# A change to a kernel

A Trainium2 kernel in raw Bass. Each change is traced through the code before it is run; then its result is given, and at the end why.

## The inputs

From the reference program:

~~~python
D_MODEL = 2048
BATCH = 1
SEQ = 256
DEPTH = 2
CHUNK = 64
Q_BLOCK = 128
N_A = DEPTH // 2
N_B = DEPTH - N_A
RWKV_HEAD = 64
RWKV_HEADS = D_MODEL // RWKV_HEAD
DECAY_LORA = max(32, int(round(1.8 * D_MODEL ** 0.5 / 32)) * 32)
AAA_LORA = max(32, int(round(1.8 * D_MODEL ** 0.5 / 32)) * 32)
GN_EPS = 64e-5
DIFF_HEADS = D_MODEL // 256
DIFF_HEAD_DIM = D_MODEL // DIFF_HEADS // 2
SUBLN_EPS = 1e-5
DEEPNORM_ALPHA = (2.0 * DEPTH) ** 0.25
DEEPNORM_BETA = (8.0 * DEPTH) ** -0.25
LN_EPS = 1e-5
DEPTH_2 = 1
N_META = 16
POOL_WIDTH = D_MODEL // 2
POOL_WINDOWS = (2, 4, 8, 16)
N_POOL_GROUPS = len(POOL_WINDOWS)
POOL_GROUP_DIM = POOL_WIDTH // N_POOL_GROUPS
CONV_WIDTH = D_MODEL // 2
CONV_KERNEL = 31
D_FF = 4 * D_MODEL
IN_COLS = POOL_WIDTH + 2 * CONV_WIDTH + 2 * D_MODEL
RMS_EPS = 1e-6
_drawn_inputs = setup_inputs
def setup_inputs(seed=0):
    out = dict(first_inputs(seed))
    for name, value in second_inputs(seed + 1).items():
        if name != "x":
            out[name + "_2"] = value
    return out
def setup_inputs(seed=0):
    import zlib
    import numpy as np
    out = dict(_drawn_inputs(seed))
    spreads = {}
    factors = {'a_mu_lora': 5.28,
     'a_w1': 8.0,
     'a_w2': 8.0,
     'a_k_k': 7.893,
     'a_k_a': 5.662,
     'a_gn_g': 5.921,
     'a_gn_b': 22.965,
     'b_lambda': 8.0,
     'b_subln_g': 7.82,
     'ln_b': 3.906,
     'b_dw_2': 3.358,
     'conv_ln_b_2': 6.52}
    for name, (base, spread) in spreads.items():
        noise = np.random.default_rng([zlib.crc32(name.encode()), seed]).standard_normal(out[name].shape)
        drawn = base * np.exp(spread * noise) if base else spread * noise
        out[name] = __import__('jax').numpy.asarray(drawn.astype(out[name].dtype))
    for name, factor in factors.items():
        out[name] = (out[name] * factor).astype(out[name].dtype)
    return out
~~~

## The kernel

This version passes the check below. Parts that the changes do not touch are left out, as marked.

~~~python
from contextlib import ExitStack
import numpy as np
import concourse.bass as bass
from concourse import mybir
F32 = mybir.dt.float32
F32R = mybir.dt.float32r
ALU = mybir.AluOpType
ACT = mybir.ActivationFunctionType
AX = mybir.AxisListType
P = 128
T = 256
C = 2048
KT = C // P
# ... lines 14 to 16 left out
META = 16
TM = T + META
FF = 4 * C
RING = 4
SLABS = 8
# ... lines 22 to 25 left out
DH = 128
# ... lines 27 to 53 left out
VECTORS = {"mu_r": 16, "mu_k": 16, "mu_v": 16, "mu_g": 16, "mu_w": 16, "mu_a": 16, "w0": 16, "a0": 16, "k_k": 16,
# ... lines 55 to 68 left out
    def do(self, ins, sig=None):
        sig = sig or self.own
        ins.then_inc(sig.sem, 1)
        sig.n += 1
        self.past.append((sig.sem, sig.n))
    def prev(self, back=1):
        self.eng.wait_ge(*self.past[-back])
def program(nc, ins, out):
    ctx = ExitStack()
    with ctx:
        def sb(name, shape, dt=F32):
            return ctx.enter_context(nc.sbuf_tensor(name, shape, dt))
        def sem(name):
            return ctx.enter_context(nc.semaphore(name))
# ... lines 83 to 87 left out
        M = sb("M", [P, KT, N])
# ... lines 89 to 92 left out
        with nc.sbuf_tensor("act_hi", [P, KT, TM], F32R) as ahi, nc.sbuf_tensor("act_lo", [P, KT, TM], F32R) as alo:
            pass
        work = sb("work", [P, 2 * KT * TM])
        with nc.sbuf_tensor("regions_r", [P, 7, 4096], F32R) as RR:
            pass
        R = sb("regions", [P, 7, 4096])
        ps = ctx.enter_context(nc.psum_tensor("ps", [P, 8, 512], F32))
# ... lines 100 to 106 left out
        def bank(b, n=1):
            return ps[:, b, :] if n == 1 else ps[:, b:b + n, :].rearrange("p b n -> p (b n)")
        raw_loaded = [sem(f"raw_loaded{q}") for q in range(RING)]
        hi_ready, lo_ready, slab_used = sem("hi_ready"), sem("lo_ready"), sem("slab_used")
# ... lines 111 to 117 stand in the diff
            xh_ready n_hi q4_ready th_ready acc_act
            acc_dve extra_loaded meta_loaded grp_loaded lam_ready lam_exp lam_done sc_mm
            sc_read sc_ready e_ready at_ready att_mm attT_ready o_mm ostd_ready on_ready ot_mm ot_ready zb_ready
# ... lines 121 to 123 left out
        S = {n: sem(n) for n in names}
        block = ctx.enter_context(nc.Block())
        G0 = {}
        g_at = 0
        for name, n in (("k", 4), ("r", 4), ("v", 4), ("g", 4), ("wout", 4), ("ks", 4), ("vs", 4), ("q", 4), ("gb", 4), ("bout", 4),
                        ("cv", 4), ("pool", 2), ("gates", 8), ("pc", 4), ("wo", 4), ("up0", 8), ("down0", 8), ("up1", 8),
                        ("down1", 8)):
            G0[name] = g_at
            g_at += n
        GROUPS = g_at
# ... lines 134 to 140 stand in the diff
        ACC_ACT = {"ks": 4, "vs": 8, "q": 12, "gb": 16, "cv": 20, "pool": 24, "gates": 26, "wo": 34, "up0": 38, "up1": 46}
        ACC_DVE = {"wout": 0, "bout": 3, "pc": 6, "down0": 10, "down1": 14}
# ... lines 143 to 154 stand in the diff
        xk = R[:, 1, :].rearrange("p (k t) -> p k t", k=KT)
        KR = R[:, 2:4, :].rearrange("p a n -> p (a n)").rearrange("p (j a t) -> p j a t", j=KT, a=2)
        by_two = lambda t_, n: t_.rearrange("p (i c a t) -> p i c a t", i=n, c=4, a=2)
# ... lines 158 to 175 left out
        H = R[:, 4, :].rearrange("p (k t) -> p k t", k=KT)
        xre = R[:, 5, :].rearrange("p (k t) -> p k t", k=KT)
        r6 = lambda at, n: R[:, 6, at:at + n]
        fold_acc, fold_tmp, cmean, accQ, accS = (r6(256, 512), r6(768, 512), r6(1280, T), r6(1536, T),
                                                        r6(1792, T))
        sq1 = [r6(2048 + T * i, T) for i in range(4)]
        sqq, r2 = (r6(3072, 1024), M[:].rearrange("p k n -> p (k n)")), r6(0, T)
        dsum, lnrow = r6(0, T), r6(128, P)
        dg = r6(768, 512).rearrange("p (b a t) -> p b a t", b=2, a=2)
        mean2, msq2, var2, std2, rstd2, nb2 = (small[:, 240 + 2 * i:242 + 2 * i] for i in range(6))
        q4, q4sq = small[:, 252:254], small[:, 254:256]
        lnc = lambda n: lnv[:, 16 * n:16 * n + 16]
        LN_G, LN_B, POST, GG, BG, GP = (0, 1), (2, 3), 4, 5, 6, 7
# ... lines 189 to 225 left out
        qT, kT, gbT = four_k(0), four_k(1), four_k(3)
        vS = R[:, 2, :].rearrange("p (b n) -> p b n", b=2)
        a5 = lambda at, n: R[:, 5, at:at + n]
        sc = a5(0, 768).rearrange("p (m k) -> p m k", m=2)
        es = a5(768, 768).rearrange("p (m k) -> p m k", m=2)
# ... lines 231 to 236 stand in the diff
        ssr = sm(32, 8).rearrange("p (b c) -> p b c", b=2)
        rsm, rstd_, rrstd, mss, mstd, mrstd = sm(40, 2), sm(42, 2), sm(44, 2), sm(46, 1), sm(47, 1), sm(48, 1)
        junk = M[:].rearrange("p k n -> p (k n)")
        rowsB = R[:, 2, :].rearrange("p (a n) -> p a n", a=2)
        vN, x2g, yg, ygg = (four_k(r) for r in (5, 2, 3, 5))
# ... lines 242 to 244 left out
        PAD = TAPS - 1 - META
# ... lines 246 to 249 left out
        cmean, crstd = R[:, 2, 3328:3584], R[:, 2, 3584:3840]
# ... lines 251 to 268 left out
        def split_hi(act, G, q):
            act.wait_ge(raw_loaded[q % RING], 16 * (2 * G + 1 + q // RING))
            if not (isinstance(G, int) and G == 0 and q < RING):
                act.wait_ge(slab_used, SLABS * G + q - RING + 1)
            nc.scalar.activation(whi[:, q % RING], wraw[:, q % RING], ACT.Copy).then_inc(hi_ready, 1)
        def split_lo(dve, G, q):
            dve.wait_ge(hi_ready, SLABS * G + q + 1)
            nc.vector.tensor_tensor(wlo[:, q % RING], wraw[:, q % RING], whi[:, q % RING].bitcast(F32),
                                    ALU.subtract).then_inc(lo_ready, 1)
        def group_slabs(eng, split, G, hook=None, slabs=SLABS, start=0):
            for u in range(start, slabs):
                g, q = (G, RING + u) if u < RING else (G + 1, u - RING)
                if not isinstance(g, int) or g < GROUPS:
                    split(eng, g, q)
                if hook:
                    hook(u)
# ... lines 285 to 384 left out
        def _(pe):
            mm = nc.tensor.matmul
# ... lines 387 to 392 left out
            def ws_group(G, outs, n, xh, xl, x_ready=None, hook=None, half_hook=None, slabs=SLABS):
                for q in range(slabs):
                    pe.wait_ge(lo_ready, SLABS * G + q + 1)
                    for kk in range(2):
                        if x_ready:
                            pe.wait_ge(S["xs_ready"], x_ready(2 * q + kk))
                        for b in range(4):
                            c = slice(b * P, (b + 1) * P)
                            o, opens = outs[b]
                            three(o, whi[:, q % RING, kk, c], wlo[:, q % RING, kk, c], xh[:, 2 * q + kk, 0:n],
                                  xl[:, 2 * q + kk, 0:n], first=q == 0 and kk == 0 and opens,
                                  last=q == SLABS - 1 and kk == 1,
                                  sig=slab_used if kk == 1 and b == 3 else None)
                        if half_hook:
                            half_hook(2 * q + kk)
                    if hook:
                        hook(q)
# ... lines 410 to 432 left out
            def packed(b0):
                return [(ps[:, b0 + b // 2, (b % 2) * T:(b % 2 + 1) * T], b % 2 == 0) for b in range(4)]
            ones, one = cs("ones"), cs("ones")[:, 0:1]
            def keep_warm(n, b, lhs=cs("ones"), rhs=cs("ident")):
                for _ in range(n):
                    mm(ps[:, b, 0:P], lhs, rhs, start=True, stop=True)
            block = lambda t_, tb: t_[:, tb * P:(tb + 1) * P]
            def last_group(G, xh, xl, hook, after):
                outs = [ps[:, b, 0:T] for b in (2, 3, 6, 7)]
                ws_group(G, [(o, True) for o in outs], T, xh, xl, hook=hook, slabs=SLABS - 2)
                for b in range(4):
                    c = slice(b * P, (b + 1) * P)
                    for q in (SLABS - 2, SLABS - 1):
                        if b == 0:
                            pe.wait_ge(lo_ready, SLABS * G + q + 1)
                        for kk in range(2):
                            done = q == SLABS - 1 and kk == 1
                            three(outs[b], whi[:, q % RING, kk, c], wlo[:, q % RING, kk, c], xh[:, 2 * q + kk, 0:T],
                                  xl[:, 2 * q + kk, 0:T], first=False, last=done,
                                  sig=slab_used if b == 3 and kk == 1 else S["tile_mm"] if done else None)
                    after(b)
            def token_sums(i, centred):
                def after(b):
# ... lines 456 to 462 stand in the diff
                    for tb in range(2):
                        mm(ps[:, 5, 2 + tb:3 + tb], block(accQ, tb), one, start=tb == 0, stop=False, skip_group_check=True)
                    for tb in range(2):
                        mm(ps[:, 5, 2 + tb:3 + tb], block(sq1[2], tb), one, start=False, stop=False, skip_group_check=True)
                    if centred:
                        pe.wait_ge(S["d_ready"], 4 * i + 4)
# ... lines 469 to 475 stand in the diff
                return after
            def mean_of(i):
                def hook(q):
                    if q == 1:
                        pe.wait_ge(S["stat_dve"], BY_DVE[f"fold{i}"])
                        mm(ps[:, 4, 0:T], ones, accS, start=True, stop=True).then_inc(S["stat_mm"], 1)
                return hook
            def spread(i, terms):
                for a_, term in enumerate(terms):
                    pe.wait_ge(S["stat_dve"], BY_DVE[f"{term}{i}"])
                    for tb in range(2):
                        m_ = mm(block(ps[:, SPREAD[a_], :], tb), ones, dg[:, tb, a_, :], start=True, stop=True)
                    m_.then_inc(S["stat_mm"], 1)
            by_chunk = lambda name: lambda k: XS[name] + chunk_of[k] + 1
# ... lines 490 to 499 left out
            def lora_zz(q):
                for n_ in (2 * q - 2, 2 * q - 1):
                    i, j2 = divmod(n_, KT // 2)
# ... lines 503 to 643 left out
            for it in range(4):
# ... lines 645 to 675 left out
                for f in range(2):
                    pe.wait_ge(S["am_ready"], 6 * it + 5 + f)
                    if it < 3:
                        pe.wait_ge(S["tok_ready"], 4 * it + f + 1)
                    m_ = within_tokens(f, f, am(1), value, last=it == 0)
                    m_.then_inc(S["first_mm"] if it else S["w_mm"], 1)
                for f in range(2):
                    within_tokens(f, 4 + f, am(2), value, last=False).then_inc(S["first_mm"], 1)
                if it:
                    pe.wait_ge(S["m_sb"], 2 * it)
                    pe.wait_ge(S["first_mm"], 4 * it)
                    into_tokens((0, 1), 0, chan(KR, 0, ts), state, first=False, sig=S["w_mm"])
                    pe.wait_ge(S["first_mm"], 4 * it + 2)
                    into_tokens((0, 1), 4, chan(KR, 1, ts), state, first=False, last=False, sig=S["state_mm"])
                if it < 3:
                    pe.wait_ge(S["tok_ready"], 4 * it + 4)
# ... lines 692 to 696 left out
                if it:
                    pe.wait_ge(S["state_mm"], 2 * it)
# ... lines 699 to 703 left out
            def turn_y(j2):
                pe.wait_ge(S["yn_ready"], min(4 + j2 // 2, 6))
                if j2 >= 6:
                    pe.wait_ge(S["z_f"], j2 - 5)
# ... lines 708 to 715 left out
            def lnv_turn(q):
                if q == 3:
                    pe.wait_ge(S["row_loaded"], 80)
                    nc.tensor.transpose(ps[:, 6, 0:80], lnrow[0:80, :], cs("ident")[0:80, 0:80]).then_inc(S["stat_mm"], 1)
            for s in range(3):
                if s == 2:
                    pe.wait_ge(S["acc_dve"], 1)
                ws_group(G0["wout"] + s, packed(2 * (s % 2)), T, ahi, alo, (lambda k: XS["z"] + k // 2 + 1) if s == 0 else None,
# ... lines 724 to 733 stand in the diff
                    for s in range(2):
# ... lines 735 to 741 stand in the diff
                    wm_group(2 * i + (G0["vs"] + s), [bank(2 * s), bank(2 * s + 1)], ahi, alo)
            def att(t):
                for h in range(AH):
# ... lines 745 to 766 left out
                    if t == FIRST_HEAD + PER * h:
                        pe.wait_ge(acc_act, ACC_ACT["q"] + h // 2 + 1)
# ... lines 769 to 774 left out
            for s in range(8):
                pe.wait_ge(acc_act, ACC_ACT["q"] + s - 1)
# ... lines 777 to 843 left out
            for s in range(4):
# ... lines 845 to 850 left out
                b0 = 4 * (s % 2)
# ... lines 852 to 922 left out
        def _(act):
            a = nc.scalar.activation
            st = Steps(act, S["act_step"])
# ... lines 926 to 976 left out
            for s in range(4):
                G = G0["k"] + s
# ... lines 979 to 991 left out
            def key_part(t):
# ... lines 993 to 1005 left out
                if w == 2:
                    if g:
                        act.wait_ge(S["kp_dve"], 2 * g)
                    for b in range(4):
                        st.do(a(tile_of(by_two(tmpA[3], 2), b), tile_of(Bc, 4 * g + b), ACT.Identity, scale=ve("k_a", 4 * g + b),
                                bias=ka1[:, 4 * g + b:4 * g + b + 1]), sig["kp_act"] if b == 3 else None)
# ... lines 1012 to 1038 left out
            for s in range(4):
                G = G0["v"] + s
# ... lines 1041 to 1050 left out
            def bonus(c, h0, h1):
# ... lines 1052 to 1055 left out
                for h in range(h0, h1):
                    i, f = divmod(h, 2)
                    at = KT * c + h
                    st.do(a(bonus_of(c)[:, h * N:(h + 1) * N], V[:, c, i, f * N:(f + 1) * N], ACT.Identity, scale=rk_sums[:, at:at + 1],
                            bias=v_mean[:, at:at + 1]),
# ... lines 1061 to 1092 left out
            for s in range(4):
                G = G0["g"] + s
# ... lines 1095 to 1135 left out
            def z_hi(j2):
                act.wait_ge(S["z_f"], j2 + 1)
# ... lines 1138 to 1146 left out
            def mean_hook(i):
                def hook(u):
                    if u == 0:
                        act.wait_ge(S["stat_mm"], MM[f"mean{i}"])
                        st.do(a(cmean, ps[:, 4, 0:T], ACT.Copy, scale=1.0 / (12 * P)), sig["stat_act"])
                    if u in (1, 2, 3):
                        act.wait_ge(S["stat_dve"], BY_DVE[f"cen{i}_{u - 1}"])
                        square_quad(H[:, 4 * u - 4:4 * u, :])
                return hook
            quads = [0]
            def square_quad(src_, bufs=sqq):
                if quads[0] > 1:
# ... lines 1159 to 1165 stand in the diff
                    act.wait_ge(S["stat_dve"], BY_DVE[f"var{i}"])
                    st.do(a(std2, var2, ACT.Sqrt, bias=eps5), sig["stat_act"])
                else:
                    act.wait_ge(S["stat_mm"], MM["sumq2"])
                    st.do(a(std2, ps[:, 5, 2:4], ACT.Sqrt, bias=eps6, scale=1.0 / C), sig["stat_act"])
# ... lines 1171 to 1177 stand in the diff
                    st.prev()
                    st.do(a(ahi[:, k0:k1, 0:T], src_[:, k0:k1, :], ACT.Copy), sig["n_hi"])
                    if c >= 3:
                        split_hi(act, nxt, c + 1)
            def centred_tile(i):
                def tile(n):
                    act.wait_ge(S["d_ready"], 4 * i + n + 1)
                    st.do(a(sq1[n], H[:, 12 + n, :], ACT.Square), sig["sq1_ready"])
                return tile
            def lnv_copy(u):
# ... lines 1188 to 1198 stand in the diff
                    group_slabs(act, split_hi, G, (lambda u, s=s: hook(8 * s + u)) if hook else None, start=start if s == 0 else 0)
                    act.wait_ge(slab_used, SLABS * (G + 1))
# ... lines 1201 to 1207 stand in the diff
            scale = DH ** -0.5
            def att(t):
                for h in range(AH):
# ... lines 1211 to 1241 left out
            def four_hi(src_, k0, c, ready, n, done, G):
                act.wait_ge(ready, n)
                act.wait_ge(slab_used, SLABS * G + (k0 + 4 * c) // 2 + 2)
                st.do(a(ahi[:, k0 + 4 * c:k0 + 4 * c + 4, 0:T], src_, ACT.Copy), done)
            def gb_evac(s):
                st.do(a(gbT[:, 4 * s:4 * s + 4, :], tiles(s), ACT.Silu), sig["acc_act"])
# ... lines 1248 to 1263 left out
            for s in range(3):
                group_slabs(act, split_hi, G0["bout"] + s)
                if s == 0:
                    meta_norm()
# ... lines 1268 to 1274 stand in the diff
                    act.wait_ge(S["acc_dve"], ACC_DVE["down1"] + c + 1)
                    for tb in range(2):
                        st.prev()
# ... lines 1278 to 1289 left out
            def rms_act(t):
                for c in {4: (0, 1), 5: (2,), 6: (3,)}.get(t, ()):
                    act.wait_ge(S["sq_free"], quads[0] - 1)
                    for k in range(4 * c, 4 * c + 4):
                        st.do(a(sqq[quads[0] % 2][:, (k % 4) * T:(k % 4 + 1) * T], H[:, k, :], ACT.Square, bias=lnc(LN_B[1])[:, k:k + 1],
                                scale=lnc(LN_G[1])[:, k:k + 1]), sig["sqq_ready"] if k % 4 == 3 else None)
                    quads[0] += 1
                if t == 9:
                    act.wait_ge(S["stat_mm"], MM["sumq_rms"])
                    st.do(a(std2, ps[:, 0, 0:2], ACT.Sqrt, bias=eps6, scale=1.0 / C), sig["stat_act"])
                if t == 11:
                    act.wait_ge(S["stat_mm"], MM["scale_rms"])
                    st.do(a(r2, ps[:, 1, 0:T], ACT.Copy), sig["stat_act"])
                if t in (12, 13, 14, 15):
                    c = t - 12
                    act.wait_ge(S["xh_ready"], XH["rms"] + c + 1)
                    act.wait_ge(slab_used, SLABS * (G0["cv"] + 1) + 2 * c + 2)
# ... lines 1307 to 1314 left out
                st.do(a(dst[:, 4 * (s % 4):4 * (s % 4) + 4, :], tiles(s), ACT.Sigmoid), sig["acc_act"])
# ... lines 1316 to 1361 left out
            for s in range(3):
                group_slabs(act, split_hi, G0["wo"] + s, wo_hook(s))
                act.wait_ge(slab_used, SLABS * (G0["wo"] + s + 1))
# ... lines 1365 to 1370 left out
            def wo_last(n):
                if n < 3:
                    act.wait_ge(S["tile_mm"], 9 + n - 2)
                else:
# ... lines 1375 to 1381 stand in the diff
                if half or s >= 2:
                    act.wait_ge(S["f_sq"], 8 * half + s - 1)
                st.do(a(frel[s % 2], bank(2 * (s % 2), 2), ACT.Relu), sig["acc_act"])
# ... lines 1385 to 1388 left out
            def residual(t):
                if t in (8, 9, 10, 11):
                    c = t - 8
                    act.wait_ge(S["xh_ready"], XH["res"] + c + 1)
                    square_quad(H[:, 4 * c:4 * c + 4, :], sqh)
                if t in (42, 46, 50, 54):
                    c = (t - 42) // 4
                    act.wait_ge(S["stat_mm"], MM[f"turn{c}"])
# ... lines 1397 to 1401 left out
            for tb in range(2):
                act.wait_ge(S["acc_dve"], ACC_DVE["down1"] + 4 + tb)
# ... lines 1404 to 1410 left out
        def _(dve):
            tt, ts_, stt = nc.vector.tensor_tensor, nc.vector.tensor_scalar, nc.vector.scalar_tensor_tensor
            st = Steps(dve, S["dve_step"])
# ... lines 1414 to 1420 left out
            def shifted(stage, u):
                dve.wait_ge(S["xp_ready"], SLABS * stage + u + 1)
                for k in (2 * u, 2 * u + 1):
                    x_ = mixed(stage, k)[:, 1:T]
# ... lines 1425 to 1473 left out
            def key_part(t):
# ... lines 1475 to 1477 left out
                j4 = slice(4 * g, 4 * g + 4)
# ... lines 1479 to 1508 left out
            for s in range(4):
                group_slabs(dve, split_lo, G0["r"] + s, r_hook(s))
                j4 = slice(4 * s, 4 * s + 4)
# ... lines 1512 to 1515 left out
            def unit_keys(g):
                j4 = slice(4 * g, 4 * g + 4)
# ... lines 1518 to 1605 left out
                st.do(nc.vector.tensor_reduce(inv[:, :, 0:t, t], prod, AX.X, ALU.add), sig["inv_ready"] if t == 15 else None)
# ... lines 1607 to 1649 left out
            def state(it):
                for p in range(2):
                    dve.wait_ge(S["m_mm"], 2 * it + p + 1)
                    new, add = M[:, p::2, :], heads(bank(6 + p), 8)
                    if it:
                        st.do(tt(new, new, add, ALU.add))
                        st.prev()
                        add = new
# ... lines 1658 to 1683 left out
            def z_full(j2):
                if 2 * j2 % EARLY == 0:
                    dve.wait_ge(S[f"late_loaded{2 * j2 // EARLY}"], 16)
                dve.wait_ge(S["zt_mm"], j2 + 1)
# ... lines 1688 to 1713 left out
            tiles = lambda s: ps[:, 2 * (s % 2):2 * (s % 2) + 2, :].rearrange("p b (c t) -> p (b c) t", c=2)
# ... lines 1715 to 1727 left out
            def fold_squares(c, n, bufs=sqq, done=sig["accq_ready"]):
                dve.wait_ge(S["sqq_ready"], folds[0] + 1)
                buf = bufs[folds[0] % 2]
# ... lines 1731 to 1739 stand in the diff
                    if extra:
                        extra(s)
                    dve.wait_ge(slab_used, SLABS * (G0[name] + s + 1))
                    j4 = slice(4 * s, 4 * s + 4)
                    st.do(stt(H[:, j4, :], other[:, j4, :], ALPHA, tiles(s), ALU.mult, ALU.add), sig["acc_dve"])
                    st.prev()
                    fold(s, 3, flat2(H[:, 4 * s:4 * s + 2, :]), flat2(H[:, 4 * s + 2:4 * s + 4, :]), accS, sig["stat_dve"])
                def hook(u):
                    if u == 0:
                        if extra:
                            extra(3)
                        dve.wait_ge(S["stat_act"], BY_ACT[f"mean{i}"])
                        st.prev()
                        st.do(stt(H[:, 12:16, :], other[:, 12:16, :], ALPHA, cmean.unsqueeze(1).broadcast_to([P, 4, T]), ALU.mult, ALU.subtract))
# ... lines 1754 to 1759 stand in the diff
                for n in range(4):
                    if n < 3:
                        dve.wait_ge(S["tile_mm"], 3 * i + n + 1)
# ... lines 1763 to 1779 stand in the diff
                    st.do(ts_(dg[:, tb, a_, :], cs("ident"), val[:, tb:tb + 1], None, ALU.mult), sig["stat_dve"] if tb else None)
            def inverse_std(name):
                dve.wait_ge(S["stat_act"], BY_ACT[name])
                st.do(nc.vector.reciprocal(rstd2, std2))
# ... lines 1784 to 1790 stand in the diff
                                ("s", 3), ("x", 5), ("l", 4), ("s", 4), ("x", 6), ("l", 5), ("s", 5), ("l", 6), ("s", 6), ("s", 7)):
                    if what == "x":
                        scale_chunk(*CHUNKS[n])
                    elif what == "l":
                        lo_chunk(i, n, src_)
                    else:
# ... lines 1797 to 1806 stand in the diff
                    st.do(tt(x_, x_, over(0, k0, k1), ALU.mult))
                    dve.wait_ge(S["stat_mm"], MM[f"shift{i}"])
                    st.prev()
                    st.do(tt(x_, x_, over(1, k0, k1), ALU.add), sig["xh_ready"])
                norm_dve(i, nxt, scale_chunk, src_)
# ... lines 1812 to 1827 stand in the diff
            for i in range(2):
                st.do(tt(lam[:, 2 * i, :], lam[:, 2 * i, :], lam[:, 2 * i + 1, :], ALU.mult))
# ... lines 1830 to 1836 left out
            scale = DH ** -0.5
# ... lines 1838 to 1876 left out
            def zmul(s):
                dve.wait_ge(S["acc_act"], ACC_ACT["gb"] + s + 1)
                dve.wait_ge(S["ot_ready"], 2 * s + 2)
                j4 = slice(4 * s, 4 * s + 4)
# ... lines 1881 to 1909 left out
            def rms_dve(t):
# ... lines 1911 to 1914 left out
                if t in (12, 13, 14, 15):
                    c = t - 12
                    j4 = slice(4 * c, 4 * c + 4)
                    dve.wait_ge(S["stat_act"], BY_ACT["r2"])
                    st.do(tt(vN[:, j4, :], vN[:, j4, :], r2.unsqueeze(1).broadcast_to([P, 4, T]), ALU.mult), sig["xh_ready"])
# ... lines 1920 to 1926 stand in the diff
                    dve.wait_ge(S["acc_act"], ACC_ACT["cv"] + s + 1)
                    x_ = A2[:, 4 * s:4 * s + 4, PAD + META:]
                    st.do(tt(x_, x_, r2.unsqueeze(1).broadcast_to([P, 4, T]), ALU.mult))
# ... lines 1930 to 1932 left out
            def cv_gate(s):
                dve.wait_ge(S["acc_act"], ACC_ACT["cv"] + 3 + s)
                x_ = A2[:, 4 * s:4 * s + 4, PAD:]
# ... lines 1936 to 1938 left out
            def conv_steps(n, limit):
                for _ in range(n):
# ... lines 1941 to 1943 left out
                    for j in (2 * pair, 2 * pair + 1):
                        w_ = ve("w_dw")[:, j * TAPS + tap:j * TAPS + tap + 1]
                        x_ = A2[:, j, tap:tap + T]
# ... lines 1947 to 1954 left out
            group_slabs(dve, split_lo, G0["cv"] + 3, lambda u: conv_steps(2, 62))
# ... lines 1956 to 1959 left out
            def pool_steps():
                dve.wait_ge(S["acc_act"], ACC_ACT["pool"] + 2)
                for g, w in enumerate(WINDOWS):
                    z, span, k = pz[:, 2 * g:2 * g + 2, :], 1, 0
                    cur = z
                    while span < w:
                        nxt = pt[k % 2]
# ... lines 1967 to 2006 left out
            for s in range(4):
                group_slabs(dve, split_lo, G0["pc"] + s, (lambda u: m_chunk((u - 1) // 2) if u in (1, 3, 5) else None) if s == 3 else None)
                dve.wait_ge(slab_used, SLABS * (G0["pc"] + s + 1))
                j4, b0 = slice(4 * s, 4 * s + 4), 4 * (s % 2)
# ... lines 2011 to 2023 left out
            def post_chunk(k0, k1):
                x_ = ygg[:, k0:k1, :]
# ... lines 2026 to 2030 left out
            def residual(t):
                if t in (4, 5, 6, 7):
                    c = t - 4
                    j4 = slice(4 * c, 4 * c + 4)
# ... lines 2035 to 2065 left out
            for half in range(2):
# ... lines 2067 to 2070 left out
                for s in range(4):
                    for part in range(2):
                        G = G0[f"down{half}"] + 2 * s + part
# ... lines 2074 to 2081 left out
                        st.do(nc.vector.tensor_copy(y_, ps[:, 2 * (s % 2):2 * (s % 2) + 2, :]), sig["acc_dve"])
# ... lines 2083 to 2108 left out
    def tiles(a):
        return np.asarray(a).reshape(-1, P).T
# ... lines 2111 to 2119 left out
    packed = [tiles(v[n]) for n in VECTORS if n != "w_dw"]
# ... lines 2121 to 2134 left out
~~~

## The check

Each version is built for the chip and then run in the instruction-level simulator with its race detector on. The run must end, and the outputs must be finite and agree with the reference within bounds. A version can fail by a data race, a semaphore race, a deadlock, NaN or inf, wrong values, a read of memory that it has not written, or a refusal by the build. The simulator fills memory that was never written with NaN and refuses most reads of bytes that still belong to an earlier tile.

## Change 1, to the kernel above

~~~diff
--- before.py
+++ after.py
@@ -111,7 +111,7 @@
         names = """vec_loaded params_loaded x_loaded0 x_loaded1 x_loaded2 x_loaded3 w1_loaded lora_loaded rest_ready xp_ready
             xm_ready xa_ready xa_hi xs_ready lora_z lora_h lora_zz lora_s1 dec_done kraw_ready kp_act kp_dve acc_free_dve
             act_step dve_step gi_ready ss_done sq_ready rn_ready rnr_ready rnx_ready rnx_bc bcm_ready rk_ready rk_bc rk_taken gain_loaded
-            bonus_ready late_loaded0 late_loaded1 silu_ready gate_stored ab_mm ab_ready ab_stored ab_loaded ab_packed inv_ready inv_ones v_centred blocks_mm blocks_ready am_mm am_ready first_mm state_mm tok_mm tok_ready lv_y lv_ysb lv_z
+            bonus_ready late_loaded0 late_loaded1 silu_ready gate_stored ab_mm ab_ready ab_stored ab_loaded ab_packed inv_ready inv_ones v_centred ks_fixed blocks_mm blocks_ready am_mm am_ready first_mm state_mm tok_mm tok_ready lv_y lv_ysb lv_z
             lv_m lv_t gn_var gn_std warm_ready w_mm w_sb u_mm u_sb y_mm y_sb m_mm m_sb yn_ready zt_mm z_f
             z_hi row_loaded out_stored x_reloaded stat_mm stat_act stat_dve
             sqq_ready sq_free accq_ready tile_mm d_ready sq1_ready
@@ -134,7 +134,7 @@
         CHUNKS = ((0, 1), (1, 2), (2, 4), (4, 6), (6, 8), (8, 12), (12, 16))
         chunk_of = [n for n, (k0, k1) in enumerate(CHUNKS) for _ in range(k0, k1)]
         XS, at_ = {}, 0
-        for name, n in (("k", 8), ("r", 8), ("v", 8), ("g", 8), ("z", 8), ("ln0", 7), ("z2", 4), ("u1", 7), ("u1b", 4), ("pc", 4),
+        for name, n in (("k", 8), ("r", 8), ("v", 8), ("g", 8), ("z", 8), ("ln0", 8), ("ln0b", 4), ("z2", 4), ("u1", 7), ("u1b", 4), ("pc", 4),
                         ("m", 4), ("u2", 7)):
             XS[name] = at_
             at_ += n
@@ -143,12 +143,13 @@
         count = lambda text: {n: i + 1 for i, n in enumerate(text.split())}
         MM = count("""rows mean0 sumd0 sumq0 scale0 shift0 mean1 sumd1 sumq1 scale1 shift1 sumq_rms scale_rms sumq2 scale2
             sumq_res turn0 turn1 turn2 turn3""")
-        BY_ACT = count("rows mean0 std0 mean1 std1 std_rms r2 std2")
+        BY_ACT = count("rows mean0 std0 over0 mean1 std1 std_rms r2 std2")
         BY_DVE = count("""fold0 cen0_0 cen0_1 cen0_2 var0 scale0 shift0 fold1 cen1_0 cen1_1 cen1_2 var1 scale1 shift1 scale_rms
             scale2""")
         SPREAD = (4, 6)
+        KS0_BANKS = (0, 1, 4, 5)
         SS_AT = (5, 10, 15, 20)
-        XH = {"ln0": 0, "u1": 7, "rms": 14, "u2": 18, "res": 25}
+        XH = {"ln0": 0, "u1": 4, "rms": 11, "u2": 15, "res": 22}
         W_in = ins["a_w_in"]
         xT_ap = ins["xT"]
         xT = R[:, 0, :].rearrange("p (k t) -> p k t", k=KT)
@@ -231,6 +232,8 @@
         attn, attT, t1, dist, On = a5(1536, 384), a5(1920, 384), a5(2304, 384), a5(2688, 384), a5(3072, 512)
         lam = a5(3584, 512).rearrange("p (a n) -> p a n", a=4)
         osq = a5(3584, 256)
+        rs_row, nb_row = a5(0, T), a5(T, T)
+        ks_cols = a5(2 * T, 8).rearrange("p (b a) -> p b a", b=4)
         sm = lambda at, n: small[:, 64 + at:64 + at + n]
         mx, nmx, rsum, rrec, oss, ostd, orstd = sm(0, 4), sm(4, 4), sm(8, 4), sm(12, 4), sm(16, 2), sm(18, 2), sm(20, 2)
         sub1, nlam, lsum, lexp, eps5, eps6 = sm(22, 2), sm(24, 1), sm(26, 2), sm(28, 2), sm(30, 1), sm(31, 1)
@@ -456,7 +459,7 @@
                     if b < 3:
                         return
                     pe.wait_ge(S["accq_ready"], (1, 2, 4)[i])
-                    pe.wait_ge(S["sq1_ready"], 4 * i + 3)
+                    pe.wait_ge(S["sq1_ready"], 4 * i - 1)
                     if centred:
                         for tb in range(2):
                             mm(ps[:, 0, tb:tb + 1], block(dsum, tb), one, start=tb == 0, stop=False, skip_group_check=True)
@@ -469,7 +472,7 @@
                         for tb in range(2):
                             m_ = mm(ps[:, 0, tb:tb + 1], block(H[:, 15, :], tb), one, start=False, stop=True, skip_group_check=True)
                         m_.then_inc(S["stat_mm"], 1)
-                    pe.wait_ge(S["sq1_ready"], 4 * i + 4)
+                    pe.wait_ge(S["sq1_ready"], 4 * i)
                     for tb in range(2):
                         m_ = mm(ps[:, 5, 2 + tb:3 + tb], block(sq1[3], tb), one, start=False, stop=True, skip_group_check=True)
                     m_.then_inc(S["stat_mm"], 1)
@@ -724,10 +727,7 @@
                          lnv_turn if s == 1 else (lambda q: [turn_y(2 * q + e) for e in range(2)] if q in (2, 3) else None) if s == 0 else None)
             pe.wait_ge(S["acc_dve"], 2)
             pe.wait_ge(S["stat_act"], BY_ACT["rows"])
-            last_group(G0["wout"] + 3, ahi, alo, mean_of(0), token_sums(0, True))
-            keep_warm(4, 1)
-            spread(0, ("scale", "shift"))
-            keep_warm(7, 1)
+            last_group(G0["wout"] + 3, ahi, alo, mean_of(0), lambda b: None)
             four_each = lambda name: lambda k: XS[name] + k // 4 + 1
             def ws_four(name, x_ready=None):
                 with pe.Fori(0, 2) as i:
@@ -735,7 +735,31 @@
                         pe.wait_ge(acc_act, 2 * i + (ACC_ACT[name] + s - 1))
                         ws_group(2 * i + (G0[name] + s), packed(2 * s), T, ahi, alo, x_ready)
             acc_act, acc_dve = S["acc_act"], S["acc_dve"]
-            ws_four("ks", by_chunk("ln0"))
+            def ln0_sums(h):
+                if h == 5:
+                    pe.wait_ge(S["accq_ready"], 1)
+                    for tb in range(2):
+                        m_ = mm(ps[:, 2, tb:tb + 1], block(dsum, tb), one, start=True, stop=True)
+                    m_.then_inc(S["stat_mm"], 1)
+                    for tb in range(2):
+                        m_ = mm(ps[:, 3, 2 + tb:3 + tb], block(accQ, tb), one, start=True, stop=True)
+                    m_.then_inc(S["stat_mm"], 1)
+                if h == 8:
+                    for a_, term in enumerate(("scale0", "shift0")):
+                        pe.wait_ge(S["stat_dve"], BY_DVE[term])
+                        for tb in range(2):
+                            m_ = mm(block(ps[:, 6 + a_, :], tb), ones, dg[:, tb, a_, :], start=True, stop=True)
+                        m_.then_inc(S["stat_mm"], 1)
+            pe.wait_ge(S["acc_dve"], 3)
+            pe.wait_ge(S["stat_act"], BY_ACT["mean0"])
+            ws_group(G0["ks"], [(ps[:, b, 0:T + 2], True) for b in KS0_BANKS], T + 2, ahi, alo,
+                     lambda k: XS["ln0"] + (k // 2 + 2 if k < 12 else 8), None, ln0_sums)
+            pe.wait_ge(S["stat_dve"], BY_DVE["var0"])
+            ws_group(G0["ks"] + 1, packed(2), T, ahi, alo, four_each("ln0b"))
+            pe.wait_ge(S["stat_act"], BY_ACT["over0"])
+            ws_group(G0["ks"] + 2, packed(6), T, ahi, alo)
+            pe.wait_ge(acc_act, ACC_ACT["ks"] + 2)
+            ws_group(G0["ks"] + 3, packed(2), T, ahi, alo)
             with pe.Fori(0, 2) as i:
                 for s in range(2):
                     pe.wait_ge(acc_act, 2 * i + (ACC_ACT["vs"] + s - 1))
@@ -1159,7 +1183,7 @@
                     act.wait_ge(S["sq_free"], quads[0] - 1)
                 st.do(a(bufs[quads[0] % 2].rearrange("p (b t) -> p b t", b=4), src_, ACT.Square), sig["sqq_ready"])
                 quads[0] += 1
-            def norm_act(i, nxt, affine, src_, tiles_done):
+            def norm_act(i, nxt, nxt_in, affine, src_, tiles_done):
                 for n in range(4):
                     tiles_done(n)
                 if i < 2:
@@ -1171,7 +1195,7 @@
                 for q in (2, 3):
                     split_hi(act, nxt, q)
                 for c, (k0, k1) in enumerate(CHUNKS):
-                    act.wait_ge(S["xh_ready"], (XH["ln0"], XH["u1"], XH["u2"])[i] + c + 1)
+                    act.wait_ge(S["xh_ready"], XH[nxt_in] + c + 1)
                     for k in range(k0, k1):
                         if affine:
                             affine(k)
@@ -1188,11 +1212,54 @@
                 if u == 5:
                     act.wait_ge(S["stat_mm"], MM["rows"])
                     st.do(a(lnv[:, 0:80], ps[:, 6, 0:80], ACT.Copy), sig["stat_act"])
+            def ln0_columns(u):
+                if u == 0:
+                    act.wait_ge(S["stat_act"], BY_ACT["rows"])
+                    for col, row in ((T, LN_G[0]), (T + 1, LN_B[0])):
+                        st.do(a(ahi[:, :, col], lnc(row), ACT.Copy), sig["n_hi"] if col > T else None)
             for s in range(3):
-                group_slabs(act, split_hi, G0["wout"] + s, lnv_copy if s == 1 else None, start=0 if s else RING)
-            group_slabs(act, split_hi, G0["wout"] + 3, mean_hook(0), slabs=6)
-            norm_act(0, G0["ks"], lambda k: st.do(a(H[:, k, :], H[:, k, :], ACT.Identity, bias=lnc(LN_B[0])[:, k:k + 1],
-                                                    scale=lnc(LN_G[0])[:, k:k + 1])), H, centred_tile(0))
+                group_slabs(act, split_hi, G0["wout"] + s, (None, lnv_copy, ln0_columns)[s], start=0 if s else RING)
+            def gained_tiles(k0, k1):
+                act.wait_ge(slab_used, SLABS * (G0["wout"] + 3) + (k1 + 1) // 2)
+                for k in range(k0, k1):
+                    st.do(a(ahi[:, k, 0:T], H[:, k, :], ACT.Copy, scale=lnc(LN_G[0])[:, k:k + 1]), sig["n_hi"] if k == k1 - 1 else None)
+            def early_tiles(u):
+                if u == 0:
+                    act.wait_ge(S["stat_mm"], MM["mean0"])
+                    st.do(a(cmean, ps[:, 4, 0:T], ACT.Copy, scale=1.0 / (12 * P)), sig["stat_act"])
+                act.wait_ge(S["stat_dve"], BY_DVE[f"cen0_{u // 2}"])
+                gained_tiles(2 * u, 2 * u + 2)
+                if u in (2, 3, 5):
+                    c = {2: 0, 3: 1, 5: 2}[u]
+                    square_quad(H[:, 4 * c:4 * c + 4, :])
+            group_slabs(act, split_hi, G0["wout"] + 3, early_tiles, slabs=6)
+            for q in (2, 3):
+                split_hi(act, G0["ks"], q)
+            act.wait_ge(S["d_ready"], 4)
+            square_quad(H[:, 12:16, :])
+            gained_tiles(12, 16)
+            def ln0_chunk(c):
+                act.wait_ge(S["xh_ready"], XH["ln0"] + c + 1)
+                for k in range(4 * c, 4 * c + 4):
+                    st.do(a(H[:, k, :], H[:, k, :], ACT.Identity, bias=lnc(LN_B[0])[:, k:k + 1], scale=lnc(LN_G[0])[:, k:k + 1]))
+                st.prev()
+                act.wait_ge(slab_used, SLABS * G0["ks"] + 2 * c + 2)
+                st.do(a(ahi[:, 4 * c:4 * c + 4, 0:T], H[:, 4 * c:4 * c + 4, :], ACT.Copy), sig["n_hi"])
+            def ln0_act(t):
+                if t == 2:
+                    act.wait_ge(S["stat_dve"], BY_DVE["var0"])
+                    st.do(a(std2, var2, ACT.Sqrt, bias=eps5), sig["stat_act"])
+                if t == 4:
+                    act.wait_ge(S["stat_mm"], MM["shift0"])
+                    st.do(a(rs_row, ps[:, 6, 0:T], ACT.Copy))
+                    st.do(a(nb_row, ps[:, 7, 0:T], ACT.Copy), sig["stat_act"])
+                    st.prev()
+                if t in (4, 6, 8, 10):
+                    ln0_chunk((t - 4) // 2)
+                if t == 15:
+                    act.wait_ge(S["ks_fixed"], 1)
+                    for b in range(4):
+                        st.do(a(kT[:, b, :], kT[:, b, :], ACT.Identity, bias=ks_cols[:, b, 1:2]), sig["acc_act"] if b == 3 else None)
             def evac_stage(name, n, evac, hook=None, start=0):
                 for s in range(n):
                     G = G0[name] + s
@@ -1201,7 +1268,12 @@
                     evac(s)
             two = lambda s: ps[:, 2 * (s % 2):2 * (s % 2) + 2, :]
             tiles = lambda s: ps[:, 2 * (s % 2):2 * (s % 2) + 2, :].rearrange("p b (c t) -> p (b c) t", c=2)
-            evac_stage("ks", 4, lambda s: st.do(a(kT[:, 4 * s:4 * s + 4, :], tiles(s), ACT.Copy), sig["acc_act"]), start=4)
+            for s in range(4):
+                group_slabs(act, split_hi, G0["ks"] + s, (lambda u, s=s: ln0_act(8 * s + u)) if s < 2 else None)
+                if s:
+                    act.wait_ge(slab_used, SLABS * (G0["ks"] + s + 1))
+                    b0 = 6 if s == 2 else 2
+                    st.do(a(kT[:, 4 * s:4 * s + 4, :], ps[:, b0:b0 + 2, :].rearrange("p b (c t) -> p (b c) t", c=2), ACT.Copy), sig["acc_act"])
             evac_stage("vs", 4, lambda s: st.do(a(vS[:, :, s * GW:(s + 1) * GW], two(s), ACT.Copy), sig["acc_act"]))
             act.wait_ge(S["lam_ready"], 1)
             st.do(a(lexp, lsum, ACT.Exp), sig["lam_exp"])
@@ -1268,7 +1340,7 @@
                 if s == 2:
                     meta_turned()
             group_slabs(act, split_hi, G0["bout"] + 3, mean_hook(1), slabs=6)
-            norm_act(1, G0["cv"], lambda k: st.do(a(vN[:, k, :], H[:, k, :], ACT.Identity, bias=lnc(BG)[:, k:k + 1],
+            norm_act(1, G0["cv"], "u1", lambda k: st.do(a(vN[:, k, :], H[:, k, :], ACT.Identity, bias=lnc(BG)[:, k:k + 1],
                                                     scale=lnc(GG)[:, k:k + 1])), vN, centred_tile(1))
             def squares(cols):
                 for c in cols:
@@ -1375,7 +1447,7 @@
                     act.wait_ge(slab_used, SLABS * (G0["wo"] + 4))
                 st.do(a(sq1[n], last_at[n], ACT.Square), sig["sq1_ready"])
                 wo_tile(n, last_at[n], 12 + n, ((ygg, GP), (yg, POST)) if n < 3 else ((ygg, GP),))
-            norm_act(2, G0["up0"], None, ygg, wo_last)
+            norm_act(2, G0["up0"], "u2", None, ygg, wo_last)
             wo_tile(3, last_at[3], 15, ((yg, POST),))
             st.do(a(std2[:, 0:1], eps6, ACT.Sqrt), sig["acc_act"])
             def up_evac(half, s):
@@ -1731,9 +1803,14 @@
                 fold(c, n, buf[:, 0:512], buf[:, 512:1024], accQ, done, sig["sq_free"])
                 folds[0] += 1
             def add_square(i, n):
-                dve.wait_ge(S["sq1_ready"], 4 * i + n + 1)
+                dve.wait_ge(S["sq1_ready"], 4 * i + n - 3)
                 st.prev()
                 st.do(tt(accQ, accQ, sq1[n], ALU.add), sig["accq_ready"] if n == 1 else None)
+            def lo_tiles(k0, k1):
+                dve.wait_ge(S["n_hi"], 2 + k0 // 2 if k0 < 12 else 8)
+                for k in range(k0, k1):
+                    st.do(stt(alo[:, k, 0:T], H[:, k, :], lnc(LN_G[0])[:, k:k + 1], ahi[:, k, 0:T].bitcast(F32), ALU.mult, ALU.subtract),
+                          sig["xs_ready"] if k == k1 - 1 else None)
             def add_residual(i, name, other, extra=None):
                 for s in range(3):
                     group_slabs(dve, split_lo, G0[name] + s, start=RING if s + i == 0 else 0)
@@ -1754,6 +1831,11 @@
                     if u < 3:
                         j4 = slice(4 * u, 4 * u + 4)
                         st.do(tt(H[:, j4, :], H[:, j4, :], cmean.unsqueeze(1).broadcast_to([P, 4, T]), ALU.subtract), sig["stat_dve"])
+                    if i == 0:
+                        lo_tiles(2 * u, 2 * u + 2)
+                        if u in (3, 4):
+                            fold_squares(u - 3, 4)
+                        return
                     for c in {2: (0,), 3: (1, 2)}.get(u, ()):
                         fold_squares(c, 3, done=None)
                 group_slabs(dve, split_lo, G0[name] + 3, hook, slabs=6)
@@ -1763,17 +1845,24 @@
                     else:
                         dve.wait_ge(slab_used, SLABS * (G0[name] + 4))
                     st.do(tt(H[:, 12 + n, :], H[:, 12 + n, :], last_at[n], ALU.add), sig["d_ready"])
-                    if n in (1, 2):
+                    if i == 0 and n:
+                        st.prev()
+                        st.do(tt(dsum, H[:, 12, :] if n == 1 else dsum, H[:, 12 + n, :], ALU.add))
+                    elif n in (1, 2):
                         st.prev()
                         st.do(tt(dsum, H[:, 12, :] if n == 1 else dsum, H[:, 12 + n, :], ALU.add))
                         add_square(i, n - 1)
+                if i == 0:
+                    return
+                moments(i, 0, 5)
+            def moments(i, d_bank, q_bank):
                 dve.wait_ge(S["stat_mm"], MM[f"sumd{i}"])
-                st.do(ts_(mean2, ps[:, 0, 0:2], 1.0 / C, None, ALU.mult))
+                st.do(ts_(mean2, ps[:, d_bank, 0:2], 1.0 / C, None, ALU.mult))
                 st.prev()
                 st.do(tt(msq2, mean2, mean2, ALU.mult))
                 dve.wait_ge(S["stat_mm"], MM[f"sumq{i}"])
                 st.prev()
-                st.do(stt(var2, ps[:, 5, 2:4], 1.0 / C, msq2, ALU.mult, ALU.subtract), sig["stat_dve"])
+                st.do(stt(var2, ps[:, q_bank, 2:4], 1.0 / C, msq2, ALU.mult, ALU.subtract), sig["stat_dve"])
             def diagonal(a_, val):
                 st.prev()
                 for tb in range(2):
@@ -1784,7 +1873,7 @@
                 diagonal(0, rstd2)
             def lo_chunk(i, c, src_):
                 k0, k1 = CHUNKS[c]
-                dve.wait_ge(S["n_hi"], (0, 7, 18)[i] + c + 1)
+                dve.wait_ge(S["n_hi"], (0, 12, 23)[i] + c + 1)
                 st.do(tt(alo[:, k0:k1, 0:T], src_[:, k0:k1, :], ahi[:, k0:k1, 0:T].bitcast(F32), ALU.subtract), sig["xs_ready"])
             def norm_dve(i, nxt, scale_chunk, src_):
                 for what, n in (("x", 0), ("x", 1), ("l", 0), ("x", 2), ("l", 1), ("x", 3), ("l", 2), ("s", 2), ("l", 3), ("x", 4),
@@ -1797,10 +1886,12 @@
                         split_lo(dve, nxt, n)
             def over(a_, k0, k1):
                 return ps[:, SPREAD[a_], 0:T].unsqueeze(1).broadcast_to([P, k1 - k0, T])
-            def ln_dve(i, nxt, src_):
+            def scale_and_shift(i):
                 inverse_std(f"std{i}")
                 st.do(stt(nb2, mean2, -1.0, rstd2, ALU.mult, ALU.mult))
                 diagonal(1, nb2)
+            def ln_dve(i, nxt, src_):
+                scale_and_shift(i)
                 def scale_chunk(k0, k1):
                     x_ = H[:, k0:k1, :]
                     dve.wait_ge(S["stat_mm"], MM[f"scale{i}"])
@@ -1812,16 +1903,49 @@
             dve.wait_ge(S["x_reloaded"], 16)
             def row_products(s):
                 if s == 2:
+                    dve.wait_ge(S["n_hi"], 1)
+                    st.do(tt(alo[:, :, T], lnc(LN_G[0]), ahi[:, :, T].bitcast(F32), ALU.subtract))
+                    st.do(tt(alo[:, :, T + 1], lnc(LN_B[0]), ahi[:, :, T + 1].bitcast(F32), ALU.subtract), sig["xs_ready"])
                     dve.wait_ge(S["stat_act"], BY_ACT["rows"])
                     st.do(tt(lnc(GG), lnc(LN_G[1]), ve("g_pre_mix"), ALU.mult))
                     st.do(tt(lnc(BG), lnc(LN_B[1]), ve("g_pre_mix"), ALU.mult))
                     st.do(tt(lnc(GP), lnc(POST), ve("g_pre_mlp"), ALU.mult))
             add_residual(0, "wout", xre, row_products)
-            ln_dve(0, G0["ks"], H)
+            for q in (2, 3):
+                split_lo(dve, G0["ks"], q)
+            def ln0_dve(t):
+                if t in (0, 1):
+                    fold_squares(2 + t, 4)
+                if t == 0:
+                    lo_tiles(12, 16)
+                if t == 2:
+                    moments(0, 2, 3)
+                    scale_and_shift(0)
+                if t in (4, 6, 8, 10):
+                    c = (t - 4) // 2
+                    x_ = H[:, 4 * c:4 * c + 4, :]
+                    dve.wait_ge(S["stat_act"], BY_ACT["over0"])
+                    st.do(tt(x_, x_, rs_row.unsqueeze(1).broadcast_to([P, 4, T]), ALU.mult))
+                    st.prev()
+                    st.do(tt(x_, x_, nb_row.unsqueeze(1).broadcast_to([P, 4, T]), ALU.add),
+                          sig["xh_ready"])
+                if t in (5, 7, 9, 11):
+                    c = (t - 5) // 2
+                    j4 = slice(4 * c, 4 * c + 4)
+                    dve.wait_ge(S["n_hi"], 8 + c + 1)
+                    st.do(tt(alo[:, j4, 0:T], H[:, j4, :], ahi[:, j4, 0:T].bitcast(F32), ALU.subtract), sig["xs_ready"])
+                if t in (12, 13):
+                    b = KS0_BANKS[2 * (t - 12)]
+                    j2 = slice(2 * (t - 12), 2 * (t - 12) + 2)
+                    dve.wait_ge(slab_used, SLABS * (G0["ks"] + 1))
+                    st.do(nc.vector.tensor_copy(ks_cols[:, j2, :], ps[:, b:b + 2, T:T + 2]))
+                    st.do(tt(kT[:, j2, :], ps[:, b:b + 2, 0:T], rs_row.unsqueeze(1).broadcast_to([P, 2, T]), ALU.mult))
+                    st.prev()
+                    for k in range(2 * (t - 12), 2 * (t - 12) + 2):
+                        st.do(stt(kT[:, k, :], nb_row, ks_cols[:, k, 0:1], kT[:, k, :], ALU.mult, ALU.add), sig["ks_fixed"] if k == 3 else None)
             slabs = lambda name, n: [group_slabs(dve, split_lo, G0[name] + s) for s in range(n)]
-            group_slabs(dve, split_lo, G0["ks"], start=4)
-            for s in range(1, 4):
-                group_slabs(dve, split_lo, G0["ks"] + s)
+            for s in range(4):
+                group_slabs(dve, split_lo, G0["ks"] + s, (lambda u, s=s: ln0_dve(8 * s + u)) if s < 2 else None)
             st.do(ts_(sub1, ve("subln"), 1.0 - LAM_INIT, None, ALU.mult))
             slabs("vs", 4)
             dve.wait_ge(S["extra_loaded"], 48)
@@ -1920,7 +2044,7 @@
                 if t in (13, 14, 15, 16):
                     c = t - 13
                     j4 = slice(4 * c, 4 * c + 4)
-                    dve.wait_ge(S["n_hi"], 14 + c + 1)
+                    dve.wait_ge(S["n_hi"], 19 + c + 1)
                     st.do(tt(alo[:, j4, 0:T], vN[:, j4, :], ahi[:, j4, 0:T].bitcast(F32), ALU.subtract), sig["xs_ready"])
                 if t in (17, 19):
                     s = (t - 17) // 2
~~~

### Trace

1. Hunks in order.
 - names: adds semaphore `ks_fixed`.
 - XS: `ln0` goes 7→8, plus `ln0b` 4.
 - `BY_ACT` gains `over0`; `KS0_BANKS` = (0,1,4,5); `XH` drops by 3 after ln0.
 - New views in R[:,5]: `rs_row` 0:256, `nb_row` 256:512, `ks_cols` 512:520.
 - `token_sums`: sq1_ready counts move down by 4.
 - PE: the wout+3 statistics and keep_warm go. `ws_four("ks")` becomes four explicit groups, the first 258 columns wide with `ln0_sums` in banks 2,3,6,7.
 - ACT: `norm_act` takes a name. New `ln0_columns`, `gained_tiles`, `early_tiles`, `ln0_chunk`, `ln0_act`, and a new ks evacuation.
 - DVE: `lo_tiles`, a changed hook and tail of `add_residual`, `moments`, `scale_and_shift`, `ln0_dve`; n_hi constants (0,12,23) and 19.

2. Algebra. Does group ks0 still give the normalized product? H is centred by `cmean`, and ahi+alo hold g·H. Columns T and T+1 hold g and b. The fix-up computes ps·rs + nb·(Wᵀg), then ACT adds the bias Wᵀb. With rs=rstd and nb=−mean·rstd this equals Wᵀ(g(H−mean)rstd+b). `dsum` now includes tile 15: n=1 gives H12+H13, n=2 adds H14, n=3 adds H15. The first twelve centred tiles sum to zero, so mean2 = dsum/C holds. accQ covers all four quads. The formula is right.

3. n_hi. The column copy gives 1, `gained_tiles` in u=0..5 give 2..7, tiles 12–15 give 8. `lo_tiles` waits `2 + k0 // 2`: 2 for k0=0, 4 for k0=4, 7 for k0=10, and 8 for k0=12. The ln0b chunks give 9..12, matching `8 + c + 1`. The next norm starts at 12, seven chunks reach 19, rms reaches 23. All constants agree.

4. xs_ready. Columns +1 and lo_tiles +2..+7, then +8. PE waits `k // 2 + 2`: k=0 gives 2, k=10 gives 7, k≥12 gives 8. Then ln0b supplies four. Columns T and T+1 are therefore written before the first 258-wide matmul. Lines `alo[:, :, T]` and `T + 1` wait n_hi 1, behind the `rows` copy of lnv.

5. Overwrite of ahi/alo during wout+3. `slab_used, SLABS*(wout+3) + (k1+1)//2`: k1=2→1, k1=8→4, k1=12→6, k1=16→8. Slab q holds tiles 2q and 2q+1, so PE is finished with each pair. In `last_group` slabs 6 and 7 signal only at b==3, and 8 covers both. DVE writes alo only behind the matching n_hi. No overlap.

6. wout+3 schedule. ACT u=0 waits mean0, which PE gives after slab 1, needing fold0. DVE u=0 waits the ACT mean, writes cen0_0, then waits n_hi 2. ACT waits cen0_0 and only then gives n_hi 2: no cycle. ACT u=2 needs cen0_1, given by DVE at u=1; ACT u=4 needs cen0_2, given at u=2. Squares come at ACT u=2,3,5; DVE folds at u=3,4. The third square needs sq_free 1, supplied by DVE u=3. The fourth needs 2, supplied by u=4, before d_ready 4. It holds.

7. ks0 schedule. DVE t=0 has slab 4 after slab 0 is used, folds quad 2 and gives xs 8. DVE t=1 needs slab 1 used, folds quad 3 and signals accq_ready 1. PE waits for that at h=5, behind slab 2, whose slab_used increment precedes the hook. At t=2 DVE needs slab 2 used, which is already issued, then sumd0 and sumq0 from h=5. ACT t=2 computes std0. PE h=8 waits scale0 and shift0, and DVE needs nothing later to give them. ACT t=4 needs slab 4 used, whose completion passes h=8. No cycle. The MM order sumd0, sumq0, scale0, shift0 matches the hooks, and BY_DVE likewise.

8. PSUM. Are banks 2 and 3 free at h=5? DVE read last_at from banks 2,3,6,7 for d_ready, before the last fold. Each statistics matmul of `ln0_sums` stands alone with start=True and writes bank 2, 3, 6 or 7, while ks0 opens its four groups in four other banks, 0, 1, 4 and 5, so the bit clearing that the Trainium skill describes for PSUM harms no open group. `acc_dve 3` frees 0,1; `mean0` frees 4; bank 5's z work precedes the consumed `z` signals. PE waits var0 before ks1 takes banks 2,3, after both DVE reads. `over0` frees 6,7 before ks2. 258 fp32 fit one 512-word bank.

9. ks0→ks1 overwrite. `ln0_chunk(c)` waits 2c+2 slabs of ks0, so tiles 4c..4c+3 are done. Could later trips deadlock? t=8 needs ks1 slab 0, whose chunk 0 came at t=4/5. t=10 needs slab 2, chunk 1 at 6/7. t=12 needs slab 4, chunk 2 at 8/9. t=14 needs slab 6, chunk 3 at 10/11. All exist beforehand. DVE's in-place scaling of H starts after over0, when ACT has finished its squares and gained tiles.

10. Fix-up. t=12 reads banks 0,1; t=13 reads 4,5 (`KS0_BANKS[2]`). slab_used for all of ks0 is awaited. Is `ks_cols` stale as a scalar operand, the hazard the Trainium skill warns of for same-engine DVE reads? `st.prev()` waits on the later product, with DVE's queue in order, before the two `stt`. ks_fixed comes once, at k==3; ACT awaits it at t=15. Each `tt` has one PSUM operand.

11. acc_act: ks0 gives 5, ks1 6, ks2 7, ks3 8. PE ks3 waits 6, so banks 2,3 are evacuated. vs s=0 waits 7 (banks 0,1 already fixed); s=1 waits 8, after ks3 has left 2,3. Evacuation picks `b0 = 6 if s == 2 else 2`, matching packed(2), packed(6), packed(2).

12. R[:,5] and other neighbours. ACT writes rs_row after shift0, later than DVE's last xre read. `sc` reuses it in attention, after the ks acc_act. dg shares bytes with fold_tmp, but folds end at t=1 and `diagonal` starts with `st.prev()`. Fold bodies and the DMA queue code are left out.

13. Later counts. sq1_ready now starts at i=1: waits 1,2 in add_square, 3,4 in token_sums; i=2 gives 7,8. accq_ready keeps one count for ln0. XH 4,11,15,22 match 4,7,4,7. The extra quad flips buffer parity, yet `quads` and `folds` both advance by four, so the pairing and `sq_free` waits stay valid. Both buffers were already used in each later norm. Users of M in omitted lines are not visible.

14. Forecast: no printed line shows a fault. The riskiest new access is ACT overwriting ahi with normalized tiles while ks0 still streams the gained ones; `act.wait_ge(slab_used, SLABS * G0["ks"] + 2 * c + 2)` closes it. Residual risk lies in omitted lines touching the changed counts or buffer parity. The version should pass.

Verdict before the run: it passes the check (chance of passing: 82 in 100).

### Result

The version passed the check. It also gave the right result on a Trainium2 chip.

## Why change 1 passed

A near version failed with a data race:

~~~text
PsumBankConflict: PSUM bank conflict (core 0): DVE READ(ps) and the earlier Activation READ(ps) both use PSUM bank 6, partitions 0-31, and nothing orders them: the earlier instruction is Activation instruction #569 and engine DVE is only synchronized with Activation instructions through #568.
Prior Instruction I-20512 : ACT Activation wait:S[stat_mm]>=6 out=[dt.float32@regions_set+20480:[[28672, 128], [1, 256]]] in=[dt.float32@ps_set+3072:[[4096, 128], [1, 256]], 0, 1, 0] func=ActivationFunctionType.Copy  update:S[act_step]++1
[cut]
~~~

From that version to this one:

~~~diff
--- before.py
+++ after.py
@@ -1925,8 +1925,8 @@
                     c = (t - 4) // 2
                     x_ = H[:, 4 * c:4 * c + 4, :]
-                    dve.wait_ge(S["stat_mm"], MM["shift0"])
-                    st.do(tt(x_, x_, ps[:, 6, 0:T].unsqueeze(1).broadcast_to([P, 4, T]) if c == 0 else rs_row.unsqueeze(1).broadcast_to([P, 4, T]), ALU.mult))
+                    dve.wait_ge(S["stat_act"], BY_ACT["over0"])
+                    st.do(tt(x_, x_, rs_row.unsqueeze(1).broadcast_to([P, 4, T]), ALU.mult))
                     st.prev()
-                    st.do(tt(x_, x_, ps[:, 7, 0:T].unsqueeze(1).broadcast_to([P, 4, T]) if c == 0 else nb_row.unsqueeze(1).broadcast_to([P, 4, T]), ALU.add),
+                    st.do(tt(x_, x_, nb_row.unsqueeze(1).broadcast_to([P, 4, T]), ALU.add),
                           sig["xh_ready"])
                 if t in (5, 7, 9, 11):
~~~

The change makes ACT copy the spread rows out of banks 6 and 7: `st.do(a(rs_row, ps[:, 6, 0:T], ACT.Copy))`, then `nb_row` from bank 7, both after `MM["shift0"]`, which counts to 6. DVE scales H with the same rows. In the near version DVE waited only for `MM["shift0"]` as well, and for `c == 0` read `ps[:, 6, 0:T]` itself. One PE increment then released both engines onto bank 6.

The message shows this pair: the ACT instruction waits `S[stat_mm]>=6`, reads `ps_set+3072` (six banks of 512) and writes `regions_set+20480` (region 5, the start of `rs_row`). DVE is ordered only through #568, one short of that copy, #569.

The passing line is `dve.wait_ge(S["stat_act"], BY_ACT["over0"])`, with `over0` = 4, followed by reads of `rs_row` and `nb_row` in SBUF. DVE no longer reads either bank there, and its wait covers ACT's copies, since the increment sits on the second one.

The deciding rule is in the message and in the Trainium skill's PSUM page: two engines may not access one bank and quadrant together, two reads included. The near version's bank 7 read likely had the same fault; the message names only bank 6.

The trace in hindsight. The forecast was right. Steps 8 and 9 come nearest to the deciding place: step 9 has DVE's scaling start "after over0", and step 8 has `over0` free banks 6 and 7 for ks2. Neither asks whether ACT and DVE could read bank 6 at the same time, which is the risk that the near version's run exposed, so the wait is credited only with protecting H and the PE reuse.

Step 7 rests partly on the unseen `fold` body for `accq_ready`, step 8 on unseen z work in bank 5, step 12 on unseen fold and DMA lines, and step 13 on unseen users of M. The pass settles these doubts for the simulator, and the correct chip result supports them for that run.

To carry over. When a change has one engine copy a PSUM row to SBUF while another engine needs the same row, check that the second waits for the copy's own signal rather than only for the matmul's, because two reads of one bank and quadrant also collide.
